# A change to a kernel

A Trainium2 kernel in raw Bass. Each change is traced through the code before it is run; then its result is given, and at the end why.

## The inputs

From the reference program:

~~~python
D_MODEL = 1024
BATCH = 1
SEQ = 512
DEPTH = 2
GRID_W = 64
CTX_LEN = 256
HEAD_DIM = 64
ROPE_THETA = 10000.0
Q_BLOCK = 128
RMS_EPS = 1e-6
H_A = 8
NOPE_A = 64
ROPE_A = 32
V_A = 64
Q_LORA = 384
KV_LORA = 256
H_B = 8
KV_B = 2
G_B = H_B // KV_B
AB_IN = Q_LORA + KV_LORA + ROPE_A + H_B * HEAD_DIM + 2 * KV_B * HEAD_DIM
AB_OUT = H_A * V_A + H_B * HEAD_DIM
H_C = 16
WIN_R = 8
WIN_C = 16
C_WIDTH = H_C * HEAD_DIM
N_GROUPS = 4
EXPERTS_PER_GROUP = 8
N_EXPERTS = N_GROUPS * EXPERTS_PER_GROUP
TOP_K = 2
D_EXPERT = 512
MOE_BLOCK = 128
N_EVEN = (DEPTH + 1) // 2
N_ODD = DEPTH // 2
RET_HEADS = 4
RET_HEAD_DIM = 128
RET_CHUNK = 128
DSA_HEADS = 8
DSA_HEAD_DIM = 64
DSA_PATTERNS = ((128, 1), (512, 4), (2048, 16))
DSA_BLOCK = 128
T5_BUCKETS = 32
T5_MAX_DIST = 2048
MLSTM_HEADS = 4
MLSTM_HEAD_DIM = 256
MLSTM_CHUNK = 128
MLSTM_CONV = 4
D_FF = 2816
FFN_CONV = 3
LN_EPS = 1e-5
DEEPNORM_ALPHA = (2.0 * DEPTH) ** 0.25
DEEPNORM_BETA = (8.0 * DEPTH) ** -0.25
N_ODD_2 = DEPTH // 2
def setup_inputs(seed=0):
    out = dict(first_inputs(seed))
    for name, value in second_inputs(seed + 1).items():
        if name != "x":
            out[name + "_2"] = value
    return out
def setup_inputs(seed=0):
    import zlib
    import numpy as np
    out = dict(_drawn_inputs(seed))
    spreads = {}
    factors = {'norm_mix': 2.919,
     'mla_q_norm': 5.634,
     'mla_kv_norm': 3.095,
     'gqa_q_norm': 6.619,
     'gqa_k_norm': 6.248,
     'na_rpb': 8.0,
     'moe_b_rg': 8.0,
     'moe_b_re': 4.073,
     'rel_bias_2': 6.45,
     'odd_conv_w_2': 5.348,
     'ffn_conv_b_2': 8.0}
    for name, (base, spread) in spreads.items():
        noise = np.random.default_rng([zlib.crc32(name.encode()), seed]).standard_normal(out[name].shape)
        drawn = base * np.exp(spread * noise) if base else spread * noise
        out[name] = __import__('jax').numpy.asarray(drawn.astype(out[name].dtype))
    for name, factor in factors.items():
        out[name] = (out[name] * factor).astype(out[name].dtype)
    return out
~~~

## The kernel

This version passes the check below. Parts that the changes do not touch are left out, as marked.

~~~python
import math
from contextlib import ExitStack
import numpy as np
import concourse.bass as bass
from concourse import mybir
F32 = mybir.dt.float32
F32R = mybir.dt.float32r
I32 = mybir.dt.int32
ACT = mybir.ActivationFunctionType
ALU = mybir.AluOpType
AX = mybir.AxisListType
PART = 128
BANK = 512
D = 1024
DC = D // PART
CTX, SEQ = 256, 512
TOK = CTX + SEQ
CTX_T, SEQ_T, TOK_T = CTX // PART, SEQ // PART, TOK // PART
LAT = slice(CTX, TOK)
DEPTH = 2
GRID_W = 64
# ... lines 22 to 24 left out
H_B, KV_B, HEAD = 8, 2, 64
# ... lines 26 to 34 left out
SLOTS, SMALL = 64, 32
RET_H, RET_D = 4, 128
# ... lines 37 to 40 left out
D_FF, FFN_CONV = 2816, 3
FC = D_FF // PART
# ... lines 43 to 46 left out
QUADS, PAIR = PART // QUAD, 2 * QUAD
# ... lines 48 to 59 left out
    at = {}
    for b, entries in enumerate(PARAM_BLOCKS):
        r = 0
        for name, rows in entries:
# ... lines 64 to 112 left out
    half, slot = np.divmod(np.arange(PART, dtype=np.float32)[:, None], np.float32(SLOTS))
# ... lines 114 to 120 left out
    col = np.arange(GRID_W)
# ... lines 122 to 126 left out
    half = RET_D // 2
# ... lines 128 to 145 left out
    def __init__(self, n, src, dst, gain, bias, size, by_column=False):
        self.n, self.src, self.dst, self.gain, self.bias, self.inv_n, self.by_column = n, src, dst, gain, bias, 1.0 / size, by_column
class Ahead:
    def __init__(self, P, pieces, into=None):
        if into is None:
            P.ahead_loads += len(pieces)
        self.pieces, self.into = pieces, P.ahead_in if into is None else into
        self.arrived = 16 * (P.ahead_loads if into is None else len(pieces))
    def start(self, sp):
        for slot, source in self.pieces:
            sp.dma_start(slot, source).then_inc(self.into, 16)
    def wait(self, eng):
        eng.wait_ge(self.into, self.arrived)
class FirstSlab:
    PARTS = 2
    def __init__(self, nc, P, first, tiles, sem):
        self.nc, self.P, self.first = nc, P, first
        self.hi, self.lo = tiles
        self.rounded, self.split = sem("first_rounded"), sem("first_split")
        self.made = False
    def pool(self, pool):
        raw = raw_slab(self.P, 0)
# ... lines 168 to 175 left out
    def wait(self, eng):
        eng.wait_ge(self.split, self.PARTS)
# ... lines 178 to 180 left out
    def __init__(self, eng, sem):
        self.eng, self.sem, self.n = eng, sem, 0
# ... lines 183 to 186 left out
def scope(nc, ctx, tag):
    sems = []
    def release():
        for s in sems:
            nc.gpsimd.sem_clear(s)
            nc.release_semaphore(s)
    ctx.callback(release)
    def sb(name, shape, dt=F32):
        return ctx.enter_context(nc.sbuf_tensor(f"{tag}_{name}", shape, dt))
    def ps(name, shape):
        return ctx.enter_context(nc.psum_tensor(f"{tag}_{name}", shape, F32))
    def sem(name):
        sems.append(nc.alloc_semaphore(f"{tag}_{name}"))
        return sems[-1]
    return sb, ps, sem
def load_stage(nc, A, K, P, ada):
    with ExitStack() as ctx:
        sb, ps, sem = scope(nc, ctx, "load")
        tokens = sb("tokens", [PART, TOK_T, D])
        rows = sb("rows", [PART, len(PARAM_BLOCKS), PART])
        turned = [ps(f"turned{n}", [PART, 4, PART]) for n in range(4)]
        const_in, tokens_in, rows_in = sem("const_in"), sem("tokens_in"), sem("rows_in")
        turned_ready, act_done, dve_done = sem("turned_ready"), sem("act_done"), sem("dve_done")
# ... lines 210 to 216 left out
            for name, tile in (("ident", P.ident), ("ones", P.ones), ("pick", P.pick)):
# ... lines 218 to 297 left out
class Conditioning:
    GROUP = 4 * BANK
    GROUPS = DEPTH * 6 * D // (4 * BANK)
    def __init__(self, nc, A, P):
        self.nc, self.A, self.P = nc, A, P
        self.used, self.copied, self.turned, self.biased, self.scaled = (
            nc.alloc_semaphore("ada_" + n) for n in ("used", "copied", "turned", "biased", "scaled"))
        self.slot, self.into, self.arrival, self.reuses = {}, {}, {}, {}
    def place(self, tag, slots, units):
        into = [self.nc.alloc_semaphore(f"ada_{tag}{n}") for n in range(len(slots))]
# ... lines 308 to 311 left out
    def scratch(self, sb):
        self.banks = ExitStack()
        self.rows = sb("rows", [PART, BANK])
        self.acc = [self.banks.enter_context(self.nc.psum_tensor(f"ada_acc{n}", [PART, BANK], F32)) for n in range(2)]
# ... lines 316 to 347 left out
        P, V, n = self.P, self.nc.vector, self.GROUP // PART
        at = P.col["b_ada"] + g * n
# ... lines 350 to 361 left out
    def __init__(self, ada, fetched, units, done):
        self.ada, self.fetched, self.units, self.done = ada, fetched, units, done
# ... lines 364 to 378 left out
    def __init__(self, nc, P, ada, sem):
        self.nc, self.P, self.ada, self.gained = nc, P, ada, sem
# ... lines 381 to 387 left out
        P = self.P
        at = P.col["gqa_q_norm"]
# ... lines 390 to 393 left out
    def __init__(self, nc, n):
        self.nc, self.m = nc, n // QUADS
# ... lines 396 to 407 left out
def norm_stage(nc, P, tag, jobs, eps, center=False, ahead=None, beside=None, group=None, squares_in=None, slab=None):
    C, n_tok = DC, sum(j.n for j in jobs)
    with ExitStack() as ctx:
        sb, ps, sem = scope(nc, ctx, tag)
        quads = [QuadRows(nc, j.n) for j in jobs]
        at = np.cumsum([0] + [j.n // QUADS for j in jobs]).tolist()
        cols = [slice(a, b) for a, b in zip(at, at[1:])]
        squares = [squares_in[:, :, 0:j.n] if squares_in is not None and n == len(jobs) - 1 else sb(f"squares{n}", [PART, C, j.n])
                   for n, j in enumerate(jobs)]
        root = sb("root", [PART, n_tok // QUADS])
# ... lines 418 to 422 left out
            mean, mean_spread = ps("mean", [PART, BANK]), ps("mean_spread", [PART, 2, BANK])
            mean_by_half = [mean_spread[:, :, 2 * a:2 * b] for a, b in zip(at, at[1:])]
        by_act, by_dve = sem("by_act"), sem("by_dve")
        summed, rooted, inverted, root_spread = sem("summed"), sem("rooted"), sem("inverted"), sem("root_spread")
# ... lines 427 to 524 left out
    def __init__(self, nc, P, gain, bias, eps, center):
        self.nc, self.P, self.gain, self.bias, self.eps, self.center = nc, P, gain, bias, eps, center
        self.quads, self.m = QuadRows(nc, SEQ), SEQ // QUADS
        self.x = [P.x[:, c, LAT] for c in range(DC)]
        self.squares = [P.h[:, c, 0:SEQ] for c in range(DC)]
        self.root, self.mean_rows = (P.h[:, n, SEQ:SEQ + self.m] for n in range(2))
        self.on_dve = [not center and c % 3 == 1 for c in range(DC)]
    def place(self, sem, single, pair):
        self.total, self.spread = single[:, 0:self.m], pair[:, :, 0:2 * self.m]
        self.table_loaded, self.mean_ready, self.mean_taken, self.mean_out, self.centered = (
            sem("norm_" + n) for n in ("table_loaded", "mean_ready", "mean_taken", "mean_out", "centered"))
        self.by_act, self.by_dve, self.summed, self.rooted, self.inverted, self.root_spread = (
            sem("norm_" + n) for n in ("by_act", "by_dve", "summed", "rooted", "inverted", "root_spread"))
        self.scaled, self.shifted = sem("norm_scaled"), sem("norm_shifted")
    def wait(self, eng):
        eng.wait_ge(self.scaled, DC)
# ... lines 541 to 557 left out
        eps = self.P.eps[:, self.eps:self.eps + 1]
# ... lines 559 to 567 left out
        self.nc.scalar.activation(self.root, self.total, ACT.Sqrt, scale=1.0 / D, bias=eps).then_inc(self.rooted, 1)
    def vector(self, dve):
        V = self.nc.vector
# ... lines 571 to 600 left out
def modulate_jobs(P, l, which, spans, by_column=False):
# ... lines 602 to 605 left out
        gain=[P.scale[:, l, which, c, w:w + 1] for c in range(DC)],
        bias=[P.mod[:, l, 3 * which * DC + c, w:w + 1] for c in range(DC)],
# ... lines 608 to 616 left out
    def __init__(self, slab, operands, shape, take, engine=None, finish=None):
        self.slab, self.operands, self.shape, self.take, self.engine, self.finish = slab, operands, shape, take, engine, finish
def split_stage(nc, P, tag, x, slabs, products, first, engines=("act", "dve"), banks=8, beside=None, slab=None, later=None, norm=None, lead=1, then=None,
                rotary=None, aside=None, last_low=None):
    n_x = x.shape[-1]
    with ExitStack() as ctx:
        sb, ps, sem = scope(nc, ctx, tag)
# ... lines 624 to 626 left out
        bank = [ps(f"bank{b}", [PART, BANK]) for b in range(banks)]
        raw_in = [sem(f"raw_in{n}") for n in range(2)]
        x_rounded, x_split, w_rounded, w_split = sem("x_rounded"), sem("x_split"), sem("w_rounded"), sem("w_split")
        first_rounded, first_split = sem("first_rounded"), sem("first_split")
        ready, step, finished = sem("ready"), sem("step"), sem("finished")
# ... lines 632 to 828 left out
def feature_slab(nc, products, slab, dst, spans, scale=None, func=None):
# ... lines 830 to 840 left out
def copy_to(nc, dst, scale=None):
# ... lines 842 to 865 left out
    def __init__(self, P, A, into, raw, hi, lo, sem):
        self.P, self.A, self.raw, self.hi, self.lo = P, A, raw, hi, lo
        self.landed, self.rounded, self.split = into, sem("wq_rounded"), sem("wq_split")
        self.QC = Q_LORA // PART
    def start(self, sp):
        heads = rows_of(self.A["mla_w_q_up"][0]).rearrange("p c (h e) -> p c h e", h=H_A)
        for c in range(self.QC):
            sp.dma_start(self.raw[:, c, 0:H_A * ROPE_A].rearrange("p (h e) -> p h e", h=H_A), heads[:, c, :, NOPE_A:]).then_inc(self.landed, 16)
            sp.dma_start(self.raw[:, c, H_A * ROPE_A:].rearrange("p (h e) -> p h e", h=H_A), heads[:, c, :, 0:NOPE_A]).then_inc(self.landed, 16)
# ... lines 875 to 883 left out
    def __init__(self, uses):
        self.at, self.need, self.made, self.done = {}, {}, {}, {}
        freed, made = [0, 0], 0
        for u, (name, ready, released) in enumerate(uses):
            self.at[name], self.need[name] = u % 2, freed[u % 2]
            made += ready
            self.made[name] = made
            freed[u % 2] += released
            self.done[name] = freed[u % 2]
# ... lines 893 to 896 left out
def up_stage(nc, P, A, K, ada, wq, cq, ckv, lows, kr, gq, gk, qa, ka, va, distances):
    QC, KVC, G = Q_LORA // PART, KV_LORA // PART, H_B // 2
    HALF, RING = TOK // 2, 3
    slots = Slots(UP_USES)
    with ExitStack() as ctx:
        sb, ps, sem = scope(nc, ctx, "up")
# ... lines 903 to 907 left out
        root = sb("root", [PART, 2, TOK // QUADS])
# ... lines 909 to 915 left out
        flat = va[:].rearrange("p t n -> p (t n)")
# ... lines 917 to 925 left out
        added, rooted, inverted, ckv_scaled = sem("added"), sem("rooted"), sem("inverted"), sem("ckv_scaled")
        ready, freed = sem("ready"), [sem(f"freed{n}") for n in range(2)]
        cos_done, rotated, copied = sem("cos_done"), sem("rotated"), sem("copied")
        distances.bias = sb("bias", [T5_BUCKETS + 1, DSA_H])
        distances.by_bucket = q_rope[0:T5_BUCKETS + 1, 0, 0:distances.SPAN]
        distances.ins, distances.made = sem("distance_ins"), sem("distance_made")
# ... lines 932 to 940 left out
        def gain(name, c=0):
# ... lines 942 to 1200 left out
            def square(n, x):
                if n >= RING:
                    act.wait_ge(added, n - RING + 1)
                S.activation(squares[n % RING], x, ACT.Square).then_inc(squared_by["act"], 1)
            def take_root(group, adds):
                act.wait_ge(added, adds)
                S.activation(root[:, group, :], total[:, group, 0:m], ACT.Sqrt, bias=P.eps[:, 0:1]).then_inc(rooted, 1)
# ... lines 1208 to 1263 left out
            def square(n, x):
                if n >= RING:
                    pool.wait_ge(added, n - RING + 1)
                G_.tensor_tensor(squares[n % RING], x, x, ALU.mult).then_inc(squared_by["pool"], 1)
# ... lines 1268 to 1294 left out
    def __init__(self, q, k, v, keys, at, first, out, bias=None, wide=0, tables=None):
        self.q, self.k, self.v, self.keys, self.at, self.first, self.out = q, k, v, keys, at, first, out
        self.bias, self.wide, self.tables = bias, wide, tables
        self.chunks = keys // PART
def grouped(tiles, make, out):
    return [make(t, t == 0, out if t == tiles - 1 else None) for t in range(tiles)]
def attention_stage(nc, P, tag, turns, ahead=None, tables=None, store=None, also=None, windows=None, rows=None):
    PIECE = 4
# ... lines 1303 to 1307 left out
    RING = LEAD + banks
    pieces = [-(-2 * t.chunks // PIECE) for t in turns]
    before = [sum(pieces[:k]) for k in range(N + 1)]
# ... lines 1311 to 1316 left out
        sb, ps, sem = scope(nc, ctx, tag)
# ... lines 1318 to 1494 left out
    def __init__(self, nc, P, kr, sem):
        self.nc, self.P, self.kr, self.m = nc, P, kr, TOK // QUADS
        self.ready, self.taken = sem("kr_ready"), sem("kr_taken")
# ... lines 1498 to 1507 left out
    def wait(self, eng):
        eng.wait_ge(self.taken, QUADS)
class ValueRows:
    STEPS = ((15, range(0, 4)), (16, range(4, TOK_T)))
    def __init__(self, nc, P, ada, units, by_feature, gv, made, weights, sem):
        self.nc, self.P, self.ada, self.units, self.by_feature, self.gv, self.made = nc, P, ada, units, by_feature, gv, made
        self.weights = weights
        self.turned, self.taken_rows = sem("gv_turned"), sem("gv_taken")
# ... lines 1516 to 1631 left out
PIECE = 4 * D_EXPERT
class Visit:
    def __init__(self, rank, number, small):
        self.rank, self.number, self.small = rank, number, small
class ExpertPlan:
    RING = 18
    OWN = 13
    def __init__(self, n_tok):
# ... lines 1640 to 1694 left out
class ExpertWeights:
    def __init__(self, nc, A, P, l, plan, sb, sem):
        self.nc, self.A, self.l, self.plan = nc, A, l, plan
        self.raw = [sb(f"raw{n}", [PART, PIECE])[:] for n in range(plan.OWN - 1)]
        self.raw += [P.h[:].rearrange("p c n -> p (c n)")[:, n * PIECE:(n + 1) * PIECE] for n in range(3)]
        self.raw += [P.ahead[:].rearrange("p c n -> p (c n)")[:, n * PIECE:(n + 1) * PIECE] for n in range(2)]
        self.late = sb("late", [PART, PIECE])[:]
        self.raw.append(self.late)
        self.raw_in = [sem(f"raw_in{n}") for n in range(plan.RING)]
# ... lines 1704 to 1713 left out
    def wait(self, pe, rank, k):
        n = self.plan.at[rank, k]
        pe.wait_ge(self.raw_in[self.plan.slot[n]], 16 * self.plan.nth[n])
    def piece(self, rank, k):
        return self.raw[self.plan.slot[self.plan.at[rank, k]]]
class RouteInputs:
    LOGITS = N_GROUPS + N_EXPERTS
    def __init__(self, A, K, l, plan, weights, sb, sem):
        self.A, self.K, self.l, self.plan, self.weights = A, K, l, plan, weights
        self.w_route = sb("w_route", [PART, DC, self.LOGITS])
        self.b_route = sb("b_route", [PART, self.LOGITS])
        self.earlier, self.count, self.slot = (sb(n, [PART, PART]) for n in ("earlier", "count", "slot"))
        self.token, self.tie, self.number = sb("token", [PART, TOK_T]), sb("tie", [PART, N_EXPERTS]), sb("number", [PART, 1])
        self.half_row, self.quarter_row = sb("half_row", [PART, plan.main]), sb("quarter_row", [PART, plan.main])
        self.w_in, self.consts_in = sem("w_in"), sem("consts_in")
        self.n_consts = 16 * 10
    def start(self, sp):
        sp.dma_start(self.w_route[:, :, 0:N_GROUPS], rows_of(self.A["moe_w_rg"][self.l])).then_inc(self.w_in, 16)
        sp.dma_start(self.w_route[:, :, N_GROUPS:], rows_of(self.A["moe_w_re"][self.l])).then_inc(self.w_in, 16)
        sp.dma_start(self.b_route[:, 0:N_GROUPS], self.A["moe_b_rg"][self.l:self.l + 1, :].to_broadcast([PART, N_GROUPS])).then_inc(self.consts_in, 16)
        sp.dma_start(self.b_route[:, N_GROUPS:], self.A["moe_b_re"][self.l:self.l + 1, :].to_broadcast([PART, N_EXPERTS])).then_inc(self.consts_in, 16)
        for name, t in (("earlier", self.earlier), ("count", self.count), ("slot", self.slot), ("token", self.token),
                        ("tie", self.tie), ("number", self.number)):
            sp.dma_start(t[:], self.K[name]).then_inc(self.consts_in, 16)
        for name, t in (("half_row", self.half_row), ("quarter_row", self.quarter_row)):
            sp.dma_start(t[:], self.K[name][:, 0:self.plan.main]).then_inc(self.consts_in, 16)
        for n in range(FIXED * PIECES):
            self.weights.fetch(sp, n, self.plan.order[n][0] - N_EXPERTS + FIXED)
def expert_stage(nc, A, K, P, l, first_tok, spans):
# ... lines 1743 to 1750 left out
    with ExitStack() as ctx:
# ... lines 1752 to 1754 left out
        raw = weights.raw
# ... lines 1756 to 1766 left out
        gathered, stored = P.pool_sems[l][0:2], P.pool_sems[l][2:4]
# ... lines 1768 to 1778 left out
        def half(s):
# ... lines 1780 to 1787 left out
        with ExitStack() as ctx:
# ... lines 1789 to 1864 left out
            RING, HALF = 3, DC // 2
# ... lines 1866 to 1887 left out
            turned = [feats_ps[:].rearrange("p c n -> p (c n)"), both_wide[:]]
            def carve(tile, at, *shape):
                size = math.prod(shape)
                flat = tile[:, at:at + size]
# ... lines 1892 to 1944 left out
            turned_ready, rows_act = passing("turned_ready"), passing("rows_act")
# ... lines 1946 to 1993 left out
            def _(pool):
# ... lines 1995 to 2010 left out
                def store(s):
# ... lines 2012 to 2054 left out
            def _(pe):
# ... lines 2056 to 2068 left out
                def row(t):
# ... lines 2070 to 2168 left out
            def _(act):
                def row(t):
# ... lines 2171 to 2415 left out
class WindowRows:
    LAST, PER = GRID_W - 1, 16
    def __init__(self, nc, A, K, P, sb, sem):
        self.nc, self.A, self.K, self.P = nc, A, K, P
        self.n_rows = H_C * REL_R // 2
        self.biases = sb("window_biases", [self.n_rows, 2, 2 * GRID_W - 1])
        self.outside = sb("window_outside", [self.n_rows, GRID_W, GRID_W])
        self.made = [sb(f"window_made{n}", [self.n_rows, self.PER, KEY_COLS]) for n in range(2)]
        self.cleared, self.ins, self.ready = sem("window_cleared"), sem("window_ins"), sem("window_ready")
        self.stored = [sem(f"window_stored{n}") for n in range(2)]
# ... lines 2426 to 2445 left out
    def store(self, sp):
# ... lines 2447 to 2454 left out
class WindowTables:
    FIRST, SECOND = 4, 10
    def __init__(self, P, sb, sem):
        self.P = P
        self.first = sb("first", [PART, COLUMN_TILES, self.FIRST, WIN_R * KEY_COLS])
        self.rest = None
        self.first_in = sem("first_in")
        self.second_in = [sem(f"second_in{j}") for j in range(COLUMN_TILES)]
        self.third_in = [sem(f"third_in{j}") for j in range(COLUMN_TILES)]
# ... lines 2464 to 2477 left out
    def wait(self, dve, i, j):
        if i == 0 and j == 0:
            dve.wait_ge(self.first_in, 32 * COLUMN_TILES * ROWS)
        if 2 * i == self.FIRST:
            dve.wait_ge(self.second_in[j], 32 * ROWS)
        if 2 * i == self.SECOND:
            dve.wait_ge(self.third_in[j], 32 * ROWS)
    def bias(self, h, j):
        return self.first[:, j, h, :] if h < self.FIRST else self.rest[:, j, h - self.FIRST, :]
class WindowValues:
    def __init__(self, nc, K, v, mixed, ends, sb, sem):
        self.nc, self.K, self.v, self.mixed, self.ends = nc, K, v, mixed, ends
        self.sides = sb("sides", [PART, 2])
        self.sides_in, self.left_ready, self.ready = sem("sides_in"), sem("left_ready"), sem("values_ready")
        self.made = 0
# ... lines 2493 to 2511 left out
def neighbourhood_attention(nc, P, tag, q, k, values, tables, ahead):
    N = H_C // 2 * COLUMN_TILES
    CHUNKS = (CTX + WIN_R * KEY_COLS) // PART
    KEYS = CHUNKS * PART
    RING = 3
    with ExitStack() as ctx:
# ... lines 2518 to 2523 left out
        turned = [ps(f"turned{n}", [PART, CHUNKS, PART]) for n in range(RING)]
# ... lines 2525 to 2527 left out
        turned_ready, turned_taken, mixed_ready, mixed_taken = (
            sem(n) for n in ("turned_ready", "turned_taken", "mixed_ready", "mixed_taken"))
        block = ctx.enter_context(nc.Block())
        def half(s):
# ... lines 2532 to 2539 left out
        def _(pe):
            def score(t):
                i, j = divmod(t, COLUMN_TILES)
                pieces = [None, *key_pieces(j)]
                for piece in pieces:
                    for s in range(2):
# ... lines 2546 to 2551 left out
                        else:
                            place, col, cols = piece
# ... lines 2554 to 2589 left out
        def _(act):
            def exponent(n):
                at = slot(n)
                act.wait_ge(topped, n + 1)
                nc.scalar.activation(raised[at], raised[at], ACT.Exp, bias=top[:, at:at + 1], scale=-1.0,
                                     accum_out=mass[:, at:at + 1]).then_inc(expd, 1)
# ... lines 2596 to 2616 left out
        def _(dve):
            V = nc.vector
            def find_top(n):
# ... lines 2620 to 2625 left out
                if n >= 4:
                    dve.wait_ge(turned_ready, n - 3)
                V.tensor_scalar(raised[at][:, 0:CTX], scores[at][:, 0:CTX], -1.0, -MASKED, ALU.mult, ALU.min,
                                accum_out=part_top[:, at:at + 1]).then_inc(part_topped, 1)
                dve.wait_ge(part_topped, n + 1)
                V.tensor_tensor_reduce(raised[at][:, CTX:], scores[at][:, CTX:], tables.bias(2 * i + s, j), -1.0, part_top[:, at:at + 1],
                                       ALU.add, ALU.min, accum_out=top[:, at:at + 1]).then_inc(topped, 1)
            def normalise(n):
                at = slot(n)
                dve.wait_ge(expd, n + 1)
                V.reciprocal(share[:, at:at + 1], mass[:, at:at + 1]).then_inc(shared, 1)
# ... lines 2637 to 2645 left out
def neighbourhood_mixer(nc, A, K, P, q, first, ahead, norms):
    with ExitStack() as ctx:
        sb, _, sem = scope(nc, ctx, "na")
# ... lines 2649 to 2665 left out
        with ExitStack() as low:
            sb, _, sem = scope(nc, low, "na_v")
# ... lines 2668 to 2671 left out
        sb, _, sem = scope(nc, ctx, "na_tab")
        tables.rest = sb("table", [PART, COLUMN_TILES, H_C - tables.FIRST, WIN_R * KEY_COLS])
        def values(j, c, h):
            cols = slice(h * HEAD, (h + 1) * HEAD)
# ... lines 2676 to 2684 left out
def window_slabs(P, w):
    return [[(raw_slab(P, n), rows_of(w)[:, :, at:at + HALF_SLAB])] for n, at in enumerate([*range(2 * D, 3 * D, HALF_SLAB), *range(0, 2 * D, HALF_SLAB)])]
def lat_norm_job(P, gain, bias):
    return [NormJob(n=SEQ, src=[P.x[:, c, LAT] for c in range(DC)], dst=[P.x[:, c, LAT] for c in range(DC)],
                            gain=[gain(c) for c in range(DC)], bias=None if bias is None else [bias(c) for c in range(DC)],
                    size=D)]
def final_norm(nc, P):
    at = P.col["norm_final"]
    return LatNorm(nc, P, lambda c: P.cols[:, at + c:at + c + 1], None, 0, False)
# ... lines 2694 to 2702 stand in the diff
        self.nc, self.A, self.K, self.P = nc, A, K, P
        self.rows = P.span[0:DSA_H, :]
    def store(self, sp):
        P = self.P
        sp.dma_start(P.t_dram.rearrange("h (p y) -> h p y", p=PART), self.rows.unsqueeze(1).to_broadcast([DSA_H, PART, self.SPAN])
                     ).then_inc(P.t_stored, 16)
        sp.wait_ge(P.t_stored, 16)
class Retention:
    STEPS = (((0, 0),), ((1, 0), (3, 3 * PART)), ((2, 0),))
    VALUES, SCORES, HEADS = 2 * RET_H, 3 * RET_H, 2
    def __init__(self, nc, K, P, sb, ps, sem, q, k, v, g, y, decay):
# ... lines 2714 to 2718 left out
        self.means, self.root = sb("means", [PART, SEQ_T, self.HEADS]), sb("root", [PART, SEQ_T])
# ... lines 2720 to 2724 left out
        self.swapped, self.turned, self.rotated = sem("swapped"), sem("turned"), sem("rotated")
        self.summed, self.centered = sem("summed"), sem("centered")
        self.scored, self.weighed, self.acc_ready, self.y_taken, self.squared = (
            sem(n) for n in ("r_scored", "weighed", "acc_ready", "y_taken", "squared"))
        self.totalled, self.rooted, self.inverted, self.spread, self.scaled, self.gated = (
            sem(n) for n in ("totalled", "rooted", "inverted", "spread", "scaled", "gated"))
# ... lines 2731 to 2739 left out
    def tensor(self, pe, n):
        T, j = self.nc.tensor, n - 2
        if 0 <= j < len(self.items):
            if j == 0:
                pe.wait_ge(self.tables_in, 32)
            if j >= 2:
                pe.wait_ge(self.turned, 2 * (j - 1))
# ... lines 2747 to 2864 left out
class DistanceTables:
    def __init__(self, P, sem, table):
        self.P, self.table = P, table
        self.table_in = [sem(f"table_in{i}") for i in range(DSA_H // 2)]
# ... lines 2869 to 2873 left out
def even_mixer(nc, A, K, P, first, ahead, slab, norm):
    with ExitStack() as ctx:
# ... lines 2876 to 2883 left out
        for n in range(7 * PER):
# ... lines 2885 to 2887 left out
            else:
                d, j0, scale = {0: (qk, 0, None), 1: (qk, RET_H, RET_D ** -0.5), 3: (g, 0, None), 4: (qkd, 0, HEAD ** -0.5),
# ... lines 2890 to 2911 left out
def convolved(nc, P, c, n_chunks, y):
# ... lines 2913 to 2915 left out
    def take(engine, result, link):
        ins = nc.vector.tensor_scalar(y, result, tap(0), None, ALU.mult)
        for back in range(1, ML_CONV):
            link(ins)
            ins = nc.vector.scalar_tensor_tensor(y[:, back:], result[:, 0:SEQ - back], tap(back), y[:, back:], ALU.mult, ALU.add)
        return ins
    return take
class MemoryGates:
    COLUMNS, FIRST, LOGS, LATE, SPREAD = 12, 14, 17, 19, 25
    HALF = SEQ // 2
    def __init__(self, nc, A, K, P, norm, sb, ps, sem, rows, key_log, minus_top, floor):
        self.nc, self.A, self.K, self.P, self.norm, self.ident = nc, A, K, P, norm, P.ident
        self.key_log, self.minus_top, self.floor = key_log, minus_top, floor
        (self.raw_i, self.raw_f, self.log_f, self.minus, self.low, self.tail, self.run, self.u, self.g, self.f_g,
         self.ones, self.row) = (rows[:, n, :] for n in range(12))
        self.bias_i, self.bias_f = sb("bias_i", [ML_H, 1]), sb("bias_f", [ML_H, 1])
        self.columns = P.cond[:, :, 0:2 * ML_H]
        self.pair = ps("spread", [PART, 2, BANK])
        self.spread = [self.pair[:, n, :] for n in range(2)]
        self.turned = self.spread[0][:, 0:SEQ_T * ML_H].rearrange("p (t h) -> p t h", h=ML_H)
        self.columns_in = sem("columns_in")
        self.made, self.raw_taken = sem("gates_made"), sem("raw_taken")
        (self.ins, self.step, self.tail_ready, self.tail_done, self.gates_ready, self.turned_ready, self.spread_ready,
         self.taken_u, self.taken_top, self.taken_floor) = (sem(n) for n in (
             "ins", "gate_step", "tail_ready", "tail_done", "gates_ready", "turned_ready", "spread_ready", "taken_u", "taken_top", "taken_floor"))
# ... lines 2941 to 3002 left out
    def tensor(self, pe, n):
# ... lines 3004 to 3021 left out
        elif 0 <= n - self.SPREAD - 1 < ML_H:
# ... lines 3023 to 3029 left out
            row = self.row[:, h * PART:(h + 1) * PART]
            T.matmul(self.spread[0][:], row, self.g, start=True, stop=True).then_inc(self.spread_ready, 1)
            T.matmul(self.spread[1][:], row, self.f_g, start=True, stop=True).then_inc(self.spread_ready, 1)
def memory_stage(nc, K, P, q, k, v, gate_o, key_log, minus_top, floor, ahead):
    DCH = ML_D // PART
    with ExitStack() as ctx:
# ... lines 3036 to 3087 left out
        def _(dve):
# ... lines 3089 to 3105 left out
            def finish(h, b):
                if b == 0:
                    largest(h)
                    invert(0)
                elif b == 1:
                    invert(1)
                    invert(2)
                elif b == 2:
                    invert(3)
                    gated(h, 0)
                else:
                    gated(h, 1)
# ... lines 3118 to 3134 left out
def odd_mixer(nc, A, K, P, first, ahead, slab, norm):
    with ExitStack() as ctx:
# ... lines 3137 to 3144 left out
        with ExitStack() as low:
            sb, ps, sem = scope(nc, low, "gates")
            rows = P.h[:].rearrange("p c n -> p (c n)")[0:ML_H].rearrange("p (k n) -> p k n", n=SEQ)
            gates = MemoryGates(nc, A, K, P, norm, sb, ps, sem, rows, key_log, minus_top, floor)
            products, whole = [], [slice(0, SEQ)]
            for n in range(WIDE // HALF_SLAB):
# ... lines 3151 to 3157 left out
                elif part == 2:
                    token_slab(nc, products, n, lambda t, at=at: v[:, t, at * HALF_SLAB:(at + 1) * HALF_SLAB], SEQ_T)
                else:
                    feature_slab(nc, products, n, lambda j, at=2 * at: o[:, at + j, :], whole, func=ACT.Sigmoid)
            split_stage(nc, P, "odd_in", P.x[:, :, LAT], half_slabs(P, w[:, 0:4 * ML_H * ML_D]), products, first, banks=6, beside=gates, slab=slab, norm=norm, lead=2)
        memory_stage(nc, K, P, qk[:, 0:QK // 2, :], qk[:, QK // 2:, :], v, o, key_log, minus_top, floor, ahead)
def up_pieces(A, P, l, s, j):
# ... lines 3165 to 3171 stand in the diff
    TURNS = (FC - 2) // RING
    with ExitStack() as ctx:
        sb, ps, sem = scope(nc, ctx, tag)
        hidden = sb("hidden", [PART, FC, SEQ])
        down = [sb(f"down{s}", [PART, D]) for s in range(RING)]
        ends = sb("ends", [PART, 2, D])
# ... lines 3178 to 3180 left out
        raw = P.ahead[:].rearrange("p (s n a) (b m) -> p s (n a b m)", s=2, n=2, m=PART)
# ... lines 3182 to 3189 left out
        def row_parts(flat):
            ends_at = [0, D, 2 * D, 2 * D + SEQ, 2 * D + 2 * SEQ]
            return [flat[:, lo:hi] for lo, hi in zip(ends_at, ends_at[1:])]
# ... lines 3193 to 3197 left out
        w_rounded, w_split, x_rounded, x_split = sem("w_rounded"), sem("w_split"), sem("x_rounded"), sem("x_split")
# ... lines 3199 to 3201 left out
        taps, shift = P.col[f"ffn_conv_w_2:{l}"], P.col["ffn_conv_b_2"] + l * FC
        if then is not None:
            @block.gpsimd
            def _(pool):
                pool.wait_ge(acc_step, 1)
                then.pool(pool)
            then.made = True
        @block.sync
        def _(sp):
            first.wait(sp)
            for s in range(2):
                sp.sem_inc(slab_in[s], 32)
            with sp.Fori(1, PAIRS) as i:
                for s in range(2):
                    sp.wait_ge(w_split, i * 2 + s - 1)
                    for slot, source in up_pieces(A, P, l, s, i * 2 + s):
                        sp.dma_start(slot, source).then_inc(slab_in[s], 16)
            for n, at in enumerate((0, (FC - 1) * PART)):
# ... lines 3220 to 3228 stand in the diff
                    sp.dma_start(down[s][:], w_down[bass.ds((i * RING + s + 1) * PART, PART), :]).then_inc(down_in[s], 16)
        @block.tensor
        def _(pe):
            def operands(s, n):
# ... lines 3233 to 3238 left out
            def multiply_first():
                slab.wait(pe)
# ... lines 3241 to 3246 left out
            def chunk(parts, j, start=False, stop=False):
                w_high, w_low, h_high, h_low = parts
                pe.wait_ge(split_done, j * 2 + 2)
                for c in range(DC):
                    if start and c == DC - 4:
                        pe.wait_ge(hidden_ready, FC + 1)
                    if start and c == DC - 2:
                        pe.wait_ge(conv_step, FC * FFN_CONV)
                    if start and c == DC - 1:
                        pe.wait_ge(hidden_ready, FC + 2)
                    m = slice(c * PART, (c + 1) * PART)
                    pairs = split_products([(w_high[:, m], w_low[:, m], h_high, h_low)])
                    for k, (lhs_t, rhs) in enumerate(pairs):
                        ins = nc.tensor.matmul(acc[c], lhs_t, rhs, start=start and k == 0, stop=stop and k == len(pairs) - 1)
                    if stop:
                        ins.then_inc(acc_done, 1)
                if not stop:
                    ins.then_inc(acc_step, 1)
            norm.tensor(pe)
            multiply_first()
            with pe.Fori(0, PAIRS - 1) as i:
                for s in (1, 0):
                    j = i * 2 + 2 - s
                    pe.wait_ge(w_split, j + 1)
                    pe.wait_ge(hidden_ready, j + 1)
                    multiply(s)
            pe.wait_ge(w_split, FC)
            pe.wait_ge(hidden_ready, FC)
# ... lines 3275 to 3281 left out
        def _(dve):
            V = nc.vector
            dve.sem_inc(hidden_ready, 2)
            def split(s, j, arrivals):
                hi, lo = (w[s][:].rearrange("p n c m -> p (n c m)") for w in (w_hi, w_lo))
                dve.wait_ge(slab_in[s], arrivals)
                V.tensor_copy(hi, raw[:, s]).then_inc(w_rounded, 1)
                dve.wait_ge(w_rounded, j + 1)
                V.tensor_tensor(lo, raw[:, s], hi.bitcast(F32), ALU.subtract).then_inc(w_split, 1)
            def convolve(s, i):
                j = i * 2 + s
                def col(at):
                    return P.cols[:, bass.ds(j + at, 1)]
# ... lines 3295 to 3328 left out
            slab.wait(dve)
            dve.sem_inc(w_rounded, 1)
            dve.sem_inc(w_split, 1)
# ... lines 3332 to 3354 left out
            dve.wait_ge(acc_step, FC - 2)
# ... lines 3356 to 3361 left out
        def _(act):
# ... lines 3363 to 3372 left out
                    silu(s, i)
            silu(0, PAIRS - 1)
            act.wait_ge(acc_ready, FC)
            act.wait_ge(down_in[0], 16)
            w_high, _, h_high, _ = parts_of[1]
# ... lines 3378 to 3423 stand in the diff
def build(nc, A, K, out):
    with ExitStack() as ctx:
        sb, _, _ = scope(nc, ctx, "all")
        P = Place(col=param_columns())
# ... lines 3428 to 3432 left out
        P.mod = sb("mod", [PART, DEPTH, 6 * DC, 2])
        P.scale = sb("scale", [PART, DEPTH, 2, DC, 2])
        P.gq_gain = sb("gq_gain", [PART, 1])
        P.eps = sb("eps", [PART, 2])
        P.root_table = sb("root_table", [PART, 1])
        P.ident, P.ones = (sb(n, [PART, PART]) for n in ("ident", "ones"))
        P.pick = sb("pick", [PART, 2, PART])
        P.ahead = sb("ahead", [PART, DC, BANK])
        P.ahead_in, P.ahead_loads = nc.alloc_semaphore("ahead_in"), 0
        P.zero, P.rows_cleared = sb("zero", [PART, 128]), nc.alloc_semaphore("rows_cleared")
        P.h_dram = nc.dram_tensor("h_rows", [TOK, D], F32, kind="Internal").ap()
        P.t_dram = nc.dram_tensor("t_rows", [DSA_H, PART * (SEQ + PART)], F32, kind="Internal").ap()
        P.w_dram = nc.dram_tensor("w_rows", [GRID_W, 2, H_C * REL_R, QUERY_COLS], F32, kind="Internal").ap()
        P.t_stored = nc.alloc_semaphore("t_stored")
        P.y_dram = nc.dram_tensor("y_rows", [Y_ROWS, D], F32, kind="Internal").ap()
        P.pool_sems = [[nc.alloc_semaphore(f"pool{l}_{n}") for n in range(8)] for l in range(DEPTH)]
# ... lines 3449 to 3459 left out
        with ExitStack() as conditioned:
# ... lines 3461 to 3466 left out
            with ExitStack() as early:
                sb, _, sem = scope(nc, early, "early")
# ... lines 3469 to 3471 left out
                norm_stage(nc, P, "mod0", modulate_jobs(P, 0, 0, both), 0, ahead=coming, group=FirstGroup(nc, P, ada, sem("gained")),
# ... lines 3473 to 3478 left out
        with ExitStack() as layer:
            sb, _, _ = scope(nc, layer, "na")
# ... lines 3481 to 3484 left out
            out_stage(nc, P, "na_out", slabs, q, whole, gated(1, CTX), coming)
        expert_stage(nc, A, K, P, 1, CTX, both[1:])
        P.o = P.h
        mixers = ((even_mixer, A["even_w_in_2"][0], A["even_w_out_2"][0]), (odd_mixer, A["odd_w_in_2"][0], A["odd_w_out_2"][0]))
        with ExitStack() as second:
            sb, _, _ = scope(nc, second, "second")
            tiles = [sb(f"first_{part}", [PART, DC, HALF_SLAB], F32R) for part in ("hi", "lo")]
            def first_slab(tag, first):
                _, _, sem = scope(nc, second, tag)
# ... lines 3494 to 3499 stand in the diff
                mixer(nc, A, K, P, first, coming, slab, norm)
                out_in, coming = coming, Ahead(P, up_pieces(A, P, l, 0, 0) + up_pieces(A, P, l, 1, 1))
                slab = first_slab(f"feed{l}", coming)
                out_stage(nc, P, f"deep_out{l}", slabs, P.o[:, :, LAT], whole, lambda j, t: add_deep(nc, P.x[:, j, LAT]), out_in, then=slab)
                feed_in, feed_slab, following = coming, slab, None
# ... lines 3505 to 3514 stand in the diff
    from concourse.bass_utils import run_bass_kernel_spmd
    nc = bacc.Bacc("TRN2", target_bir_lowering=False, num_devices=1)
    arrays, A, K = {}, {}, {}
    for kind, group, place in (("in", inputs, A), ("const", shape_constants(), K)):
        for name, value in group.items():
            a = np.ascontiguousarray(value)
            arrays[f"{kind}_{name}"] = a
            place[name] = nc.dram_tensor(f"{kind}_{name}", a.shape, mybir.dt.from_np(a.dtype), kind="ExternalInput").ap()
# ... lines 3523 to 3526 left out
~~~

## The check

Each version is built for the chip and then run in the instruction-level simulator with its race detector on. The run must end, and the outputs must be finite and agree with the reference within bounds. A version can fail by a data race, a semaphore race, a deadlock, NaN or inf, wrong values, a read of memory that it has not written, or a refusal by the build. The simulator fills memory that was never written with NaN and refuses most reads of bytes that still belong to an earlier tile. The race detector takes semaphore waits and drains, with what follows from them, as order. Queue order serves between TensorE's matmuls and transposes, except in the row-tile case below; on another engine it does not order a compute instruction's write after an earlier compute instruction's read, whatever the distance. It also counts as data races, when nothing orders them, two engines on one PSUM bank and 32-partition quadrant, reads included; two matmuls from different row tiles of one tiling mode into one bank and quadrant; and two Pool instructions in which different Q7 cores both read or both write the same 16 partitions, the cores being counted from each operand's start partition. A wait on an engine's compute instruction covers its earlier compute instructions. Most reads of SBUF or PSUM bytes last written under another tensor's name are refused, padding included.

## Change 1, to the kernel above

~~~diff
--- before.py
+++ after.py
@@ -2694,9 +2694,6 @@
 def layer_norm(nc, P, l, which):
     g, b = (P.col[n] + (2 * l + which) * DC for n in ("ln_g_2", "ln_b_2"))
     return LatNorm(nc, P, lambda c: P.cols[:, g + c:g + c + 1], lambda c: P.cols[:, b + c:b + c + 1], 1, True)
-def last_norm(nc, P):
-    g, b = (P.col[n] + (2 * DEPTH - 1) * DC for n in ("ln_g_2", "ln_b_2"))
-    norm_stage(nc, P, "last", lat_norm_job(P, lambda c: P.cols[:, g + c:g + c + 1], lambda c: P.cols[:, b + c:b + c + 1]), 1, center=True)
 class Distances:
     SPAN = SEQ + PART
     def __init__(self, nc, A, K, P):
@@ -3165,7 +3162,7 @@
     w = rows_of(A["ffn_w_up_2"][l])
     slot = P.ahead[:].rearrange("p (s n a) (b m) -> p s n (a b) m", s=2, n=2, m=PART)
     return [(slot[:, s, n], w[:, :, bass.ds(j * PART + n * D_FF, PART)]) for n in range(2)]
-def ffn_stage(nc, A, P, l, first, slab, norm, then):
+def ffn_stage(nc, A, P, l, first, slab, norm, then, last):
     tag = f"ffn{l}"
     PAIRS = FC // 2
     RING = 4
@@ -3220,9 +3217,11 @@
                 sp.dma_start(ends[:, n, :], w_down[at:at + PART, :]).then_inc(ends_in, 16)
             for s in range(RING):
                 sp.dma_start(down[s][:], w_down[(1 + s) * PART:(2 + s) * PART, :]).then_inc(down_in[s], 16)
+            sp.wait_ge(w_split, FC)
             if then is not None:
-                sp.wait_ge(w_split, FC)
                 then.first.start(sp)
+            if last is not None:
+                last.start(sp)
             with sp.Fori(1, TURNS) as i:
                 for s in range(RING):
                     sp.wait_ge(split_done, (i * RING + s + 2 - RING) * 2)
@@ -3378,46 +3377,92 @@
             nc.scalar.activation(w_high, down[0][:], ACT.Copy).then_inc(second_rounded, 1)
             nc.scalar.activation(h_high, hidden[:, 1, :], ACT.Copy).then_inc(second_rounded, 1)
             silu(1, PAIRS - 1)
-def store_stage(nc, P, out):
+class LastRows:
+    def __init__(self, nc, A, P):
+        flat = P.h[:].rearrange("p c n -> p (c n)")
+        self.A, self.gain, self.bias = A, flat[:, 0:D], flat[:, D:2 * D]
+        self.into = nc.alloc_semaphore("last_rows_in")
+    def start(self, sp):
+        for row, name in ((self.gain, "ln_g_2"), (self.bias, "ln_b_2")):
+            sp.dma_start(row, self.A[name][DEPTH - 1, 1:2, :].to_broadcast([PART, D])).then_inc(self.into, 16)
+    def wait(self, eng):
+        eng.wait_ge(self.into, 32)
+def last_stage(nc, P, last, out):
     with ExitStack() as ctx:
-        sb, ps, sem = scope(nc, ctx, "store")
-        rows = [sb(f"rows{n}", [PART, D]) for n in range(2)]
-        turned = [[ps(f"turned{n}{half}", [PART, BANK]) for half in range(2)] for n in range(2)]
-        turned_ready, act_done, dve_done = sem("turned_ready"), sem("act_done"), sem("dve_done")
-        stored = [sem(f"stored{n}") for n in range(2)]
+        sb, ps, sem = scope(nc, ctx, "last")
+        rows = [sb(f"rows{t}", [PART, D]) for t in range(SEQ_T)]
+        raw = [sb(f"raw{n}", [PART, D]) for n in range(2)]
+        junk = sb("junk", [PART, D])
+        minus_mean, spent, root, inverse = (sb(n, [PART, SEQ_T]) for n in ("minus_mean", "spent", "root", "inverse"))
+        turned = [ps(f"turned{t}", [PART, 2, BANK]) for t in range(SEQ_T)]
+        turned_ready, meaned, squared, rooted = sem("turned_ready"), sem("meaned"), sem("squared"), sem("rooted")
+        table_loaded, gained, inverted, finished, stored = (sem(n) for n in ("table_loaded", "gained", "inverted", "finished", "stored"))
         block = ctx.enter_context(nc.Block())
+        PARTS = 2
+        def flat(t):
+            return turned[t][:].rearrange("p h m -> p (h m)")
+        def col(x, t):
+            return x[:, t:t + 1]
         @block.tensor
         def _(pe):
             for t in range(SEQ_T):
-                if t >= 2:
-                    pe.wait_ge(act_done, t - 1)
-                    pe.wait_ge(dve_done, t - 1)
                 for c in range(DC):
                     half, at = divmod(c * PART, BANK)
-                    last = nc.tensor.transpose(turned[t % 2][half][:, at:at + PART], P.x[:, c, CTX + t * PART:CTX + (t + 1) * PART], P.ident[:])
-                last.then_inc(turned_ready, 1)
+                    ins = nc.tensor.transpose(turned[t][:, half, at:at + PART], P.x[:, c, CTX + t * PART:CTX + (t + 1) * PART], P.ident[:])
+                ins.then_inc(turned_ready, 1)
         @block.scalar
         def _(act):
-            for t in range(SEQ_T):
+            def mean(t):
                 act.wait_ge(turned_ready, t + 1)
                 if t >= 2:
-                    act.wait_ge(stored[t % 2], 16 * (t // 2))
-                nc.scalar.activation(rows[t % 2][:, 0:BANK], turned[t % 2][0][:], ACT.Copy).then_inc(act_done, 1)
+                    act.wait_ge(squared, t - 1)
+                nc.scalar.activation(raw[t % 2][:], flat(t), ACT.Copy, scale=-1.0 / D, accum_out=col(minus_mean, t)).then_inc(meaned, 1)
+            def square(t):
+                act.wait_ge(meaned, t + 1)
+                if t > 0:
+                    act.wait_ge(squared, t)
+                nc.scalar.activation(junk[:], raw[t % 2][:], ACT.Square, scale=-float(D), bias=col(minus_mean, t), accum_out=col(spent, t)).then_inc(squared, 1)
+            def take_root(t):
+                act.wait_ge(squared, t + 1)
+                nc.scalar.activation(col(root, t), col(spent, t), ACT.Sqrt, scale=1.0 / D, bias=P.eps[:, 1:2]).then_inc(rooted, 1)
+            nc.scalar.activation(P.root_table[:], P.eps[:, 1:2], ACT.Sqrt).then_inc(table_loaded, 1)
+            mean(0)
+            for t in range(SEQ_T):
+                square(t)
+                if t + 1 < SEQ_T:
+                    mean(t + 1)
+                take_root(t)
         @block.vector
         def _(dve):
+            V = nc.vector
+            def center(t):
+                dve.wait_ge(meaned, t + 1)
+                V.scalar_tensor_tensor(rows[t][:], flat(t), col(minus_mean, t), last.gain, ALU.add, ALU.mult).then_inc(gained, 1)
+            def finish(t, parts):
+                dve.wait_ge(rooted, t + 1)
+                V.reciprocal(col(inverse, t), col(root, t)).then_inc(inverted, 1)
+                dve.wait_ge(inverted, t + 1)
+                dve.wait_ge(gained, t + 1)
+                for n in range(parts):
+                    m = slice(n * D // parts, (n + 1) * D // parts)
+                    V.scalar_tensor_tensor(rows[t][:, m], rows[t][:, m], col(inverse, t), last.bias[:, m], ALU.mult, ALU.add).then_inc(finished, 1)
+            last.wait(dve)
+            center(0)
             for t in range(SEQ_T):
-                dve.wait_ge(turned_ready, t + 1)
-                if t >= 2:
-                    dve.wait_ge(stored[t % 2], 16 * (t // 2))
-                nc.vector.tensor_copy(rows[t % 2][:, BANK:], turned[t % 2][1][:]).then_inc(dve_done, 1)
+                if t + 1 < SEQ_T:
+                    center(t + 1)
+                finish(t, PARTS if t == SEQ_T - 1 else 1)
         @block.sync
         def _(sp):
-            for t in range(SEQ_T):
-                sp.wait_ge(act_done, t + 1)
-                sp.wait_ge(dve_done, t + 1)
-                sp.dma_start(out[0, t * PART:(t + 1) * PART, :], rows[t % 2][:]).then_inc(stored[t % 2], 16)
-            for n in range(2):
-                sp.wait_ge(stored[n], 16 * (SEQ_T // 2))
+            for t in range(SEQ_T - 1):
+                sp.wait_ge(finished, t + 1)
+                sp.dma_start(out[0, t * PART:(t + 1) * PART, :], rows[t][:]).then_inc(stored, 16)
+            t = SEQ_T - 1
+            for n in range(PARTS):
+                m = slice(n * D // PARTS, (n + 1) * D // PARTS)
+                sp.wait_ge(finished, SEQ_T + n)
+                sp.dma_start(out[0, t * PART:(t + 1) * PART, m], rows[t][:, m]).then_inc(stored, 16)
+            sp.wait_ge(stored, 16 * (SEQ_T - 1 + PARTS))
 class Place:
     def __init__(self, col):
         self.col = col
@@ -3494,6 +3539,7 @@
                 return FirstSlab(nc, P, first, tiles, sem)
             coming = ahead(half_slabs(P, mixers[0][1]))
             slab, norm = first_slab("mixer0", coming), final_norm(nc, P)
+            last = LastRows(nc, A, P)
             for l, (mixer, w_in, w_out) in enumerate(mixers):
                 slabs = half_slabs(P, w_out)
                 first, coming = coming, ahead(slabs)
@@ -3505,10 +3551,9 @@
                 if l + 1 < DEPTH:
                     coming = ahead(half_slabs(P, mixers[l + 1][1][:, 0:4 * ML_H * ML_D]))
                     slab = following = first_slab(f"mixer{l + 1}", coming)
-                ffn_stage(nc, A, P, l, feed_in, feed_slab, layer_norm(nc, P, l, 0), following)
+                ffn_stage(nc, A, P, l, feed_in, feed_slab, layer_norm(nc, P, l, 0), following, last if following is None else None)
                 norm = layer_norm(nc, P, l, 1)
-        last_norm(nc, P)
-        store_stage(nc, P, out)
+        last_stage(nc, P, last, out)
 _OUT = ((1, SEQ, D), "float32")
 def kernel(**inputs):
     import concourse.bacc as bacc
~~~

### Trace

1. The hunks in order.
- `last_norm` is removed.
- `ffn_stage` gains the argument `last`.
- In the sync block of `ffn_stage`, `sp.wait_ge(w_split, FC)` becomes unconditional and `last.start(sp)` follows it.
- `LastRows`: gain is flat `P.h[:, 0:1024]`, bias is flat `P.h[:, 1024:2048]`, semaphore `last_rows_in`. `last_stage` replaces `store_stage`: four `rows`, two `raw`, `junk`, four [128, 4] columns, four PSUM tensors [128, 2, 512], nine semaphores.
- `build` makes `last`, passes it to layer 1 only, and calls `last_stage`.

2. PSUM space and operands. Each `turned[t]` is 2 × 512 × 4 = 4096 bytes, two banks; four make eight banks, 16 KiB. The removed `last_norm` ran at the same place and needed PSUM of its own; PSUM allocated outside the stages, such as `ada_acc`, is likely released by then. Each transpose writes 128 columns inside one bank (c = 0..3 half 0, c = 4..7 half 1). `flat(t)` reads 1024 fp32 columns; the Trainium skill, "ScalarE: Activation LUTs", allows a PSUM free dimension of 4K. `center` takes one PSUM tensor input, one SBUF input and an SBUF pointer scalar, all from partition 0, which is legal. SBUF: seven rows of 4 KiB, 28 KiB, after `second` has closed.

3. Can the two new DMAs overwrite `P.h` under a reader? They write flat columns 0..2047. With `P.h` used as [128, 8, 768] (`P.h[:, c, 0:SEQ]`, `P.h[:, n, SEQ:SEQ + m]`), this covers chunk 0 (0..767), chunk 1 (768..1535) and columns 0..511 of chunk 2. That holds `squares[0..2]`, `root` (512..639) and `mean_rows` (1280..1407) of the `LatNorm` running inside this `ffn_stage`. The sync queue waits `w_split >= FC` = 22. DVE gives one count by `dve.sem_inc(w_split, 1)` and one for each `split`, so 22 is the last split, j = 21. That split follows `slab_in` for chunk 21, and its `raw` slot DMA waited `w_split >= 20`. On TensorE `norm.tensor(pe)` precedes `multiply_first()`. Whether the chain from the last split reaches back over every norm read depends on the lines between 3295 and 3354, which are left out. What is printed: `w_hi[s]` has two slots, so the split of chunk 21 overwrites weights that the multiply of chunk 19 read, and that multiply consumed the normalised x. No fault shows here. Earlier reads of `P.o` belong to `out_stage`, a finished block.

4. Does anything overwrite gain or bias afterwards? `parts_of` comes from `row_parts(flat)`, spans 0, 1024, 2048, 2560, 3072 of some flat tile. If one of those were `P.h`, the copies `activation(w_high, down[0][:], ACT.Copy)` would land on the gain. The lines that build `parts_of` are left out, so this stays open and does not enter the verdict. The DMA writes under the name of `P.h`, and `center` reads under it, after `last.wait(dve)` with 2 × 16 = 32.

5. The moved wait. In layer 1 `w_split` reaches 22 from DVE. The DMAs that feed it are all issued in the `Fori(1, PAIRS)` loop above the wait, and layer 0 has the same counts. `ends` and the first four `down` loads are also issued before it. The wait is met.

6. ScalarE order: table load, mean(0), square(0), mean(1), root(0), square(1), mean(2), root(1), square(2), mean(3), root(2), square(3), root(3).
- mean(2) overwrites `raw[0]`, read by square(0): `act.wait_ge(squared, t - 1)` = 1 closes it. mean(3) waits 2, covering square(1) on `raw[1]`.
- square(t) waits `meaned >= t + 1` for `raw` and the bias column, and `squared >= t` for the reuse of `junk`.
- root(t) waits `squared >= t + 1`.
Every count waited for comes from an instruction issued earlier on the queue or from TensorE, which waits on nothing. No cycle.

7. Do two engines meet on a bank? The Trainium skill, "PSUM — Partial Sum Buffer", warns that reads against reads on one bank and quadrant collide. ScalarE reads `turned[t]` only in mean(t); square(t) reads `raw` in SBUF. DVE reads it in center(t) behind `dve.wait_ge(meaned, t + 1)`, so the ScalarE read is complete, and through it `turned_ready >= t + 1`. mean(t) starts after the eighth transpose of tile t, and matmuls complete in program order by that same page. While DVE reads tile 0 (its two banks), ScalarE reads tile 1 and TensorE writes tile 2 or 3: distinct banks. No tile is reused, so the removed `act_done` and `dve_done` waits have nothing left to guard.

8. DVE order: center(0), center(1), finish(0), center(2), finish(1), center(3), finish(2), finish(3). finish(t) waits `rooted`, then `inverted >= t + 1` for the pointer scalar, then `gained >= t + 1` for `rows[t]`. The two parts of finish(3) touch columns 0..511 and 512..1023, disjoint. `minus_mean` column t is read by both ScalarE and DVE in SBUF, while mean(t + 1) writes the next column, other bytes.

9. Stores. `finished` counts 1, 2, 3 for tiles 0..2, then 4 and 5. The sync queue waits 1, 2, 3, then `SEQ_T + n` = 4, 5. Only DVE increments it. Five DMAs share `stored`, and the only wait is 16 × 5 = 80, the full total. `table_loaded` is never waited on. It is cleared in `release`, which was registered first and so runs after the block has closed; `meaned >= 1` also covers that earlier ScalarE instruction. `last_rows_in` is used once.

10. Values. mean(t) computes -x/1024 with `accum_out`, giving the sum -mean, provided the accumulator starts fresh and adds; `exponent` uses `accum_out=mass` in this way with Exp. Whether Copy accepts an accumulator output at build time the Trainium skill does not say; Copy here has an immediate scale and no pointer bias. square(t): `raw` × (-1024) + (-mean) = x - mean, exact since 1024 is a power of two, squared and summed into `spent`. root = sqrt(spent/1024 + eps[1]), and eps index 1 is what `last_norm` passed. The output is (x - mean) × gain × inverse + bias. The old gain column was (2·DEPTH - 1)·DC, row 3, which is [1, 1] of a [2, 2, 1024] array; the new slice `[DEPTH - 1, 1:2, :]` is that row. Feature order along the free axis is c·128 + p, matching the rows. `P.x` was finished by the previous block.

11. Weighing. No printed line shows a fault. The riskiest new accesses are the DVE read of `turned[t]` next to the ScalarE read, closed by `dve.wait_ge(meaned, t + 1)`, and the DMA into `P.h`, placed behind `sp.wait_ge(w_split, FC)`. The open risks are a use of `P.h` by the down projection, an incomplete chain to the norm reads, and the builder's view of Copy with an accumulator. The forecast is a pass.

Verdict before the run: it passes the check (chance of passing: 70 in 100).

### Result

The version passed the check. It also gave the right result on a Trainium2 chip.

## Why change 1 passed

A near version failed with a data race:

~~~text
PsumBankConflict: PSUM bank conflict (core 0): Activation READ(last_turned0) and the earlier DVE READ(last_turned0) both use PSUM bank 0, partitions 0-31, and nothing orders them: the earlier instruction is DVE instruction #2457 and engine Activation is only synchronized with DVE instructions through #2456.
[cut]
~~~

From that version to this one:

~~~diff
--- before.py
+++ after.py
@@ -3392,4 +3392,5 @@
         sb, ps, sem = scope(nc, ctx, "last")
         rows = [sb(f"rows{t}", [PART, D]) for t in range(SEQ_T)]
+        raw = [sb(f"raw{n}", [PART, D]) for n in range(2)]
         junk = sb("junk", [PART, D])
         minus_mean, spent, root, inverse = (sb(n, [PART, SEQ_T]) for n in ("minus_mean", "spent", "root", "inverse"))
@@ -3414,10 +3415,12 @@
             def mean(t):
                 act.wait_ge(turned_ready, t + 1)
+                if t >= 2:
+                    act.wait_ge(squared, t - 1)
+                nc.scalar.activation(raw[t % 2][:], flat(t), ACT.Copy, scale=-1.0 / D, accum_out=col(minus_mean, t)).then_inc(meaned, 1)
+            def square(t):
+                act.wait_ge(meaned, t + 1)
                 if t > 0:
                     act.wait_ge(squared, t)
-                nc.scalar.activation(junk[:], flat(t), ACT.Copy, scale=-1.0 / D, accum_out=col(minus_mean, t)).then_inc(meaned, 1)
-            def square(t):
-                act.wait_ge(meaned, t + 1)
-                nc.scalar.activation(junk[:], flat(t), ACT.Square, bias=col(minus_mean, t), accum_out=col(spent, t)).then_inc(squared, 1)
+                nc.scalar.activation(junk[:], raw[t % 2][:], ACT.Square, scale=-float(D), bias=col(minus_mean, t), accum_out=col(spent, t)).then_inc(squared, 1)
             def take_root(t):
                 act.wait_ge(squared, t + 1)
~~~

The tightest place is `turned[t]` in `last_stage`, which ScalarE and DVE both read. The rule comes from the check and from the Trainium skill, "PSUM — Partial Sum Buffer": two engines on one bank and quadrant collide, reads included, and colliding readers mostly get wrong data. The message agrees.

In the near version `square(t)` also read `flat(t)`. It waited on `meaned` >= t + 1, the same count that releases `center(t)`, so both reads of `last_turned0` were free together. The message names the tensor, the engines, bank 0 and partitions 0-31. The only DVE read of `turned[0]` is `center(0)`, so that is DVE instruction #2457; `mean(0)` comes before it through `meaned`, so the pair is `square(0)` and `center(0)`, with Activation synchronized only through #2456.

Here `mean(t)` is ScalarE's single PSUM read. It leaves -x/1024 in `raw[t % 2]`, and `square(t)` reads that SBUF copy with `scale=-float(D)`. Then `dve.wait_ge(meaned, t + 1)` places the DVE read after ScalarE's last use of those two banks. `center` reads `flat(t)` in both versions; only here does that wait cover every ScalarE read. The two `raw` slots are reused behind `act.wait_ge(squared, t - 1)`: 1 for `mean(2)`, 2 for `mean(3)`. The `junk` writes follow `act.wait_ge(squared, t)`. The chip run gave the right result separately from the simulator pass.

The trace in hindsight. Step 7 decided it: `square(t)` reads `raw` in SBUF, so `dve.wait_ge(meaned, t + 1)` covers ScalarE's one read of `turned[t]`. One sentence of step 5 is false: the `Fori(1, PAIRS)` loop issues the loads of chunks 2 to 21 only, while chunk 1 comes from the `Ahead` built with `up_pieces(A, P, l, 1, 1)`, which `first.wait(sp)` awaits before the loop; its conclusion that the wait is met still holds. Steps 3 and 4 rested on left-out lines (the chain from the last split back to the norm reads, and the tile behind `parts_of`), as did step 2's claim that all eight banks are free and step 5's counts. Step 10 assumed that Copy takes `accum_out` and starts fresh. The pass settles these: the build accepted eight banks and the accumulator, no race was reported on `P.h`, and the values show gain and bias intact.

To carry over. When a change lets ScalarE and VectorE both read one bank and quadrant of a PSUM tile, list every such read on each engine and check that the wait releasing the second engine covers the first engine's last read there, not only its first, unless the later reads are themselves ordered behind the second engine's.
